# A change to a kernel

A Trainium2 kernel in raw Bass. Each change is traced through the code before it is run; then its result is given, and at the end why.

## The inputs

From the reference program:

~~~python
D_MODEL = 1024
BATCH = 1
SEQ = 256
DEPTH = 1
DEC_BATCH = 1
DEC_SEQ = 512
PAST_LEN = 128
GRID_W = 64
D_MIX = D_MODEL
D_ATTN = D_MIX // 2
D_CONV = D_MIX - D_ATTN
HEAD_DIM = 64
N_HEADS = D_ATTN // HEAD_DIM
NA_ROWS_MAX = 8
NA_COLS = 16
CONV_WIDTH = 31
N_GROUPS = 4
EXPERTS_PER_GROUP = 8
N_EXPERTS = N_GROUPS * EXPERTS_PER_GROUP
TOP_K = 2
D_EXPERT = D_MODEL // 2
MOE_BLOCK = 128
EPS = 1e-6
D_IN = 3 * D_ATTN + 2 * D_CONV
kernel_name = 'hymba_natten_conformer_hmoe_encoder'
_drawn_inputs = setup_inputs
def setup_inputs(seed: int = 0) -> dict:
    key = jax.random.key(seed)
    ks = jax.random.split(key, 24)
    f32 = jnp.float32
    nrm = lambda k, s, sc: jax.random.normal(k, s, f32) * sc
    return {
        'x_prompt': nrm(ks[0], (BATCH, SEQ, D_MODEL), 1.0),
        'x_sample': nrm(ks[1], (DEC_BATCH, DEC_SEQ, D_MODEL), 1.0),
        'norm1_g': 1.0 + nrm(ks[2], (DEPTH, D_MODEL), 0.02),
        'w_in': nrm(ks[3], (DEPTH, D_MODEL, D_IN), D_MODEL ** -0.5),
        'rpb': nrm(ks[4], (DEPTH, N_HEADS, 2 * NA_ROWS_MAX - 1, 2 * NA_COLS - 1), 0.1),
        'attn_out_g': 1.0 + nrm(ks[5], (DEPTH, D_ATTN), 0.02),
        'conv_w': nrm(ks[6], (DEPTH, CONV_WIDTH, D_CONV), CONV_WIDTH ** -0.5),
        'conv_b': nrm(ks[7], (DEPTH, D_CONV), 0.02),
        'conv_ln_g': 1.0 + nrm(ks[8], (DEPTH, D_CONV), 0.02),
        'conv_ln_b': nrm(ks[9], (DEPTH, D_CONV), 0.02),
        'conv_out_g': 1.0 + nrm(ks[10], (DEPTH, D_CONV), 0.02),
        'w_out': nrm(ks[11], (DEPTH, D_MIX, D_MODEL), D_MIX ** -0.5),
        'norm2_g': 1.0 + nrm(ks[12], (DEPTH, D_MODEL), 0.02),
        'w_group': nrm(ks[13], (DEPTH, D_MODEL, N_GROUPS), D_MODEL ** -0.5),
        'b_group': nrm(ks[14], (DEPTH, N_GROUPS), 0.01),
        'w_expert': nrm(ks[15], (DEPTH, N_GROUPS, D_MODEL, EXPERTS_PER_GROUP), D_MODEL ** -0.5),
        'b_expert': nrm(ks[16], (DEPTH, N_GROUPS, EXPERTS_PER_GROUP), 0.01),
        'w_e_gate': nrm(ks[17], (DEPTH, N_EXPERTS, D_MODEL, D_EXPERT), D_MODEL ** -0.5),
        'w_e_up': nrm(ks[18], (DEPTH, N_EXPERTS, D_MODEL, D_EXPERT), D_MODEL ** -0.5),
        'w_e_down': nrm(ks[19], (DEPTH, N_EXPERTS, D_EXPERT, D_MODEL), D_EXPERT ** -0.5),
        'final_g': 1.0 + nrm(ks[20], (D_MODEL,), 0.02),
    }
def setup_inputs(seed=0):
    import zlib
    import numpy as np
    out = dict(_drawn_inputs(seed))
    spreads = {}
    factors = {'conv_ln_g': 2.76,
     'conv_out_g': 2.671,
     'b_group': 15.766,
     'b_expert': 15.764,
     'final_g': 8.711,
     'attn_out_g': 4.898,
     'conv_ln_b': 5.516,
     'norm2_g': 3.916}
    for name, (base, spread) in spreads.items():
        noise = np.random.default_rng([zlib.crc32(name.encode()), seed]).standard_normal(out[name].shape)
        drawn = base * np.exp(spread * noise) if base else spread * noise
        out[name] = __import__('jax').numpy.asarray(drawn.astype(out[name].dtype))
    for name, factor in factors.items():
        out[name] = (out[name] * factor).astype(out[name].dtype)
    return out
~~~

## The kernel

This version passes the check below. Parts that the changes do not touch are left out, as marked.

~~~python
from contextlib import ExitStack
import numpy as np
import concourse.bass as bass
from concourse import mybir
ALU = mybir.AluOpType
ACT = mybir.ActivationFunctionType
F32 = mybir.dt.float32
I32 = mybir.dt.int32
U32 = mybir.dt.uint32
AX = mybir.AxisListType
P = 128
D = 1024
KD = D // P
GRID = 64
LS, LP = 512, 256
T = LS + LP
NT = T // P
NTS = LS // P
RS, RP = LS // GRID, LP // GRID
H, DH = 8, 64
DA = H * DH
JC = (D - DA) // P
TAPS = 31
HALO = TAPS // 2
EPS = 1e-6
NEG = -1e30
G, EG = 4, 8
E = G * EG
F = 512
KF = F // P
BLK = 64
MAXB = 2 * T // BLK + E
XROWS = -(-(MAXB + 1) * BLK // P) * P
ZERO_TILES = -(-XROWS // P // 8)
NR = G + E
MAXN = T // BLK
RPBW = 127
RPBROWS = 15
VARIANTS = [(RS, 16, 0, 0, 32), (RS, 16, 16, 8, 32), (RS, 16, 48, 32, 32), (RP, 32, 0, 0, 64), (RP, 32, 32, 0, 64)]
NV = len(VARIANTS)
VARIANT_OF = [0, 1, 1, 2, 3, 4]
KEYS_AT = [0, 64, 192, 256, LS, LS]
VALUES_AT = [(0, 2), (1, 3), (3, 5), (4, 6), (7, 8), (7, 8)]
STRIP_ROWS = [2 * v[0] - 1 for v in VARIANTS]
STRIP_SIZE = [v[1] * n * v[4] for v, n in zip(VARIANTS, STRIP_ROWS)]
STRIP_AT = [sum(STRIP_SIZE[:i]) for i in range(NV)]
STRIPS = sum(STRIP_SIZE)
V_N1, V_CW, V_CB, V_LG, V_LB, V_GO = 0, KD, KD + JC * TAPS, KD + JC * TAPS + JC, KD + JC * TAPS + 2 * JC, KD + JC * TAPS + 3 * JC
NVEC = V_GO + KD
CHUNKS = [("conv", 0), ("v", 0), ("v", 1), ("qk", 0), ("conv", 1), ("qk", 1), ("conv", 2), ("qk", 2), ("qk", 3), ("conv", 3)]
WBUFS = 3
OUT_CHUNKS = 4
def chunk_columns(kind, i):
    if kind == "conv":
        return 3 * DA + P * i, 3 * DA + (D - DA) + P * i
    if kind == "qk":
        return P * i, DA + P * i
    return 2 * DA + 2 * P * i, 2 * DA + 2 * P * i + P
def plan():
    order, att, taps, left, qk_done = [], 0, [], NATT, 0
    for c, (kind, i) in enumerate(CHUNKS):
        for g in range(NT if kind == "v" else 4):
            for half in range(2):
                order.append(("win", c, g, half))
                if att < min(NATT, 12 * qk_done):
                    order.append(("att", att))
                    att += 1
                for _ in range(3 if kind == "v" or g < 2 else 2):
                    if taps:
                        order.append(("tap", *taps.pop(0)))
# ... lines 71 to 82 left out
NATT = H * NT + 2
ORDER = plan()
def accumulation_groups():
    at, n = {}, 0
    for c, (kind, _) in enumerate(CHUNKS):
        for g in range(NT if kind == "v" else 4):
            at[c, g] = n
            n += 1
    return at
GROUP_AT = accumulation_groups()
RAW_AFTER = {3: (0, 1), 5: (2, 3), 7: (4,), 8: (5,), 9: (6,), 10: (7,)}
def taken_out():
    out, copies = {}, 0
    for (c, g), n in GROUP_AT.items():
        kind, i = CHUNKS[c]
        if kind == "conv":
            out[n] = ("sig" if g % 2 else "z", 2 * i + g // 2 + 1)
        else:
            copies += 1
            out[n] = ("copy", copies)
    return out
TAKEN_OUT = taken_out()
def copies_after(kind, i):
    c = CHUNKS.index((kind, i))
    return TAKEN_OUT[GROUP_AT[c, (NT if kind == "v" else 4) - 1]][1]
def arrivals():
    at, count = [], [0] * WBUFS
    for c in range(len(CHUNKS) + OUT_CHUNKS):
        count[c % WBUFS] += 32 if c < len(CHUNKS) else 16
        at.append(count[c % WBUFS])
    return at
WIN_TARGET = arrivals()
def encoder(nc, x_prompt, x_sample, w_in, rpb, vectors, w_out, norm2, router_w, router_b,
            w_gate, w_up, w_down, final_g, y_prompt, y_sample):
    strips = nc.dram_tensor("strips", (H, STRIPS), F32, kind="Internal").ap()
    rows = nc.dram_tensor("rows", (XROWS, D), F32, kind="Internal").ap()
    def rows_of(x_p, x_s, t):
        if t < NTS:
            n = P // RS
            return x_s[0].rearrange("(r c) d -> c r d", c=GRID)[n * t:n * t + n]
        n = P // RP
        return x_p[0].rearrange("(r c) d -> c r d", c=GRID)[n * (t - NTS):n * (t - NTS) + n]
    with ExitStack() as ctx:
        def sb(name, shape, dt=F32):
            return ctx.enter_context(nc.sbuf_tensor(name, shape, dt))
        def sem(name):
            return ctx.enter_context(nc.semaphore(name))
        ring = sb("ring", [P, 2, (2 * KD * F + KF * D)])
        slot0, slot1 = ring[:, 0, :], ring[:, 1, :]
        hT = slot1[:, 0:KD * T].rearrange("p (k n) -> p k n", k=KD)
        mT = hT
        wst = slot1[:, KD * T:].rearrange("p (b k n) -> p b k n", b=WBUFS, k=KD)
        qT = slot0[:, 0:4 * T].rearrange("p (j n) -> p j n", j=4)
        kT = slot0[:, 4 * T:8 * T].rearrange("p (j n) -> p j n", j=4)
        vals = slot0[:, 8 * T:8 * T + 9 * DA].rearrange("p (j n) -> p j n", j=9)
        mask = slot0[:, 8 * T + 9 * DA:8 * T + 9 * DA + NV * 256].rearrange("p (v n) -> p v n", v=NV)
        gate_w = [ring[:, s, 0:KD * F].rearrange("p (k f) -> p k f", k=KD) for s in range(2)]
        up_w = [ring[:, s, KD * F:2 * KD * F].rearrange("p (k f) -> p k f", k=KD) for s in range(2)]
        down_w = [ring[:, s, 2 * KD * F:].rearrange("p (k d) -> p k d", k=KF) for s in range(2)]
        gath = slot0[:, 0:4 * D].rearrange("p (b j d) -> p b j d", b=2, j=2)
        x = sb("x", [P, NT, D])
        ZW = HALO + LS + HALO + LP + HALO
        CW = ZW - 2 * HALO
        mid = sb("mid", [P, 2 * ZW + 2 * CW + JC * T + 4 * NV * 256])
        zpad = mid[:, 0:2 * ZW].rearrange("p (b n) -> p b n", b=2)
        conv = mid[:, 2 * ZW:2 * ZW + 2 * CW].rearrange("p (b n) -> p b n", b=2)
        o = 2 * ZW + 2 * CW
        conv_out = mid[:, o:o + JC * T].rearrange("p (j n) -> p j n", j=JC)
        zn = mid[:, o:o + NT * 512].rearrange("p (t n) -> p t n", t=NT)
        o += JC * T
        raw = mid[:, o:o + 2 * NV * 256].rearrange("p (b v n) -> p b v n", b=2, v=NV)
        bias = mid[:, o + 2 * NV * 256:].rearrange("p (b v n) -> p b v n", b=2, v=NV)
        h2 = mid[:, 0:NT * D].rearrange("p (t d) -> p t d", t=NT)
        h2T = mid[:, NT * D:NT * D + 2 * D].rearrange("p (b k n) -> p b k n", b=2, k=KD)
        xb = mid[0:BLK, 0:D]
        xT = mid[:, D:D + KD * BLK].rearrange("p (k n) -> p k n", k=KD)
        sG = mid[64:128, 2 * D:2 * D + F]
        hb = mid[0:BLK, 2 * D + F:2 * D + 2 * F]
        hbT = mid[:, 3 * D:3 * D + KF * BLK].rearrange("p (k n) -> p k n", k=KF)
        yb = mid[:, 3 * D + 512:4 * D]
        attn = sb("attn", [P, NT, DA])
        fin_g = attn[:, 0:2, :].rearrange("p a b -> p (a b)")
        scr = sb("scr", [P, 3 * D])
        xs = scr[:, 0:2 * D].rearrange("p (b d) -> p b d", b=2)
        junk = scr[:, 2 * D:3 * D]
        neg_s = scr[:, 0:512].rearrange("p (b n) -> p b n", b=2)
        prob = scr[:, 512:1024].rearrange("p (b n) -> p b n", b=2)
        probT = scr[:, 1024:1536].rearrange("p (b n) -> p b n", b=2)
        sig = scr[:, 1536:2048]
        sq = scr[:, 0:1024].rearrange("p (b n) -> p b n", b=2)
        n2 = sb("n2", [P, D])
        zeros = sb("zeros", [P, D])
        vec = sb("vec", [P, NVEC])
        wr = sb("wr", [P, KD, NR])
        br = sb("br", [P, NR])
        ident = sb("ident", [P, P])
        tri = sb("tri", [P, P])
        ones = sb("ones", [P, P])
        w8 = sb("w8", [P, EG])
        w4 = sb("w4", [P, G])
        thr = sb("thr", [P, MAXN - 1])
        half_neg = sb("half_neg", [P, NT])
        ss1 = sb("ss1", [P, NT]); r1 = sb("r1", [P, NT])
        ssa = sb("ssa", [P, NT]); ra = sb("ra", [P, NT])
        ssc = sb("ssc", [P, NT]); rc = sb("rc", [P, NT])
        ss2 = sb("ss2", [P, NT]); r2 = sb("r2", [P, NT])
        ssf = sb("ssf", [P, NT]); rf = sb("rf", [P, NT])
        bst = sb("bst", [P, NT, 6]); mv = sb("mv", [P, NT, 2]); rl = sb("rl", [P, NT])
        nmax = sb("nmax", [P, 2]); rsum = sb("rsum", [P, 2, NT]); rinv = sb("rinv", [P, 2, NT])
        lg = sb("lg", [P, NT, NR])
        g1 = sb("g1", [P, NT]); gd = sb("gd", [P, NT, G]); ge = sb("ge", [P, NT, G])
        gpi = sb("gpi", [P, NT]); gp = sb("gp", [P, NT])
        t4 = sb("t4", [P, NT, G]); t1 = sb("t1", [P, NT]); ohg = sb("ohg", [P, NT, G])
        es = sb("es", [P, NT, EG]); es2 = sb("es2", [P, NT, EG])
        m1 = sb("m1", [P, NT]); m2 = sb("m2", [P, NT]); t8 = sb("t8", [P, NT, EG])
        oh = sb("oh", [P, 2, NT, EG])
        dd = sb("dd", [P, NT]); ex = sb("ex", [P, NT]); gate1 = sb("gate1", [P, NT]); gate2 = sb("gate2", [P, NT])
        o = (NT + 2) * D
        el = mid[:, o:o + NT * E].rearrange("p (t g e) -> p t g e", t=NT, g=G)
        sel = mid[:, o + NT * E:o + 3 * NT * E].rearrange("p (j t e) -> p j t e", j=2, t=NT)
        both = mid[:, o + 3 * NT * E:o + 4 * NT * E].rearrange("p (t e) -> p t e", t=NT)
        pos = mid[:, o + 4 * NT * E:o + 5 * NT * E].rearrange("p (t e) -> p t e", t=NT)
        posd = mid[:, o + 5 * NT * E:o + 6 * NT * E].rearrange("p (t e) -> p t e", t=NT)
        cmpb = mid[:, o + 6 * NT * E:o + 6 * NT * E + E * (MAXN - 1)].rearrange("p (e n) -> p e n", e=E)
        cnt = sb("cnt", [P, E]); nblk = sb("nblk", [P, E])
        onesr = sb("onesr", [P, E]); endb = sb("endb", [P, E]); st64 = sb("st64", [P, E])
        destf = sb("destf", [P, 2, NT])
        dest = sb("dest", [P, 2, NT], U32)
        table = sb("table", [1, 3 * E], I32)
        ps = ctx.enter_context(nc.psum_tensor("ps", [P, 8, 512], F32))
        x_in = [sem(f"x_in{t}") for t in range(NT)]
        vec_in, small_in, n2_in, fin_in = sem("vec_in"), sem("small_in"), sem("n2_in"), sem("fin_in")
        win_in = [sem(f"win_in{b}") for b in range(WBUFS)]
        strip_out, raw_in = sem("strip_out"), [sem("raw_in0"), sem("raw_in1")]
        zero_out = sem("zero_out")
        consts = sem("consts")
        sq1, root1, xs_ready, xps, h_ready = sem("sq1"), sem("root1"), sem("xs_ready"), sem("xps"), sem("h_ready")
        win_done = sem("win_done")
        copy_done = sem("copy_done")
        sig_ready, z_done, conv_done = sem("sig_ready"), sem("z_done"), sem("conv_done")
        bias_ready, zeros_ready, ssc_ready = sem("bias_ready"), sem("zeros_ready"), sem("ssc_ready")
        s_done, neg_done, exp_done, pt_done, ptc_done, o_done, attn_done = (
            sem("s_done"), sem("neg_done"), sem("exp_done"), sem("pt_done"), sem("ptc_done"), sem("o_done"), sem("attn_done"))
        dch = sem("dch")
        pch = sem("pch")
        ct_done, stat_done, rootl, zn_ready, zt_done, silu_done, sq_ready, ssc_done, ssa_done, rootc, roota = (
            sem("ct_done"), sem("stat_done"), sem("rootl"), sem("zn_ready"), sem("zt_done"), sem("silu_done"),
            sem("sq_ready"), sem("ssc_done"), sem("ssa_done"), sem("rootc"), sem("roota"))
        at_done, mta_done = sem("at_done"), sem("mta_done")
        wout_scaled, wout_done, x2_done = sem("wout_scaled"), sem("wout_done"), sem("x2_done")
        sq2, root2, h2_ready, h2t_done, h2t_ready, lg_done = (
            sem("sq2"), sem("root2"), sem("h2_ready"), sem("h2t_done"), sem("h2t_ready"), sem("lg_done"))
        gd_ready, ge_ready, both_ready, rank_done, dd_ready, ex_ready, dest_ready, table_ready = (
            sem("gd_ready"), sem("ge_ready"), sem("both_ready"), sem("rank_done"), sem("dd_ready"), sem("ex_ready"),
            sem("dest_ready"), sem("table_ready"))
        scattered = sem("scattered")
        gu_in = [[sem(f"gu_in{s}{q}") for q in range(2)] for s in range(2)]
        dn_in = [[sem(f"dn_in{s}{q}") for q in range(2)] for s in range(2)]
        xb_in, xt_ps, xt_ready, gu_done, sg_ready, hb_ready, ht_ps, ht_ready, y_done, y_evac, y_out = (
            sem("xb_in"), sem("xt_ps"), sem("xt_ready"), sem("gu_done"), sem("sg_ready"), sem("hb_ready"),
            sem("ht_ps"), sem("ht_ready"), sem("y_done"), sem("y_evac"), sem("y_out"))
        pe_passed, pool_passed = sem("pe_passed"), sem("pool_passed")
        gath_in = [sem("gath_in0"), sem("gath_in1")]
        xf_done, sqf, rootf, fin_done, out_done = sem("xf_done"), sem("sqf"), sem("rootf"), sem("fin_done"), sem("out_done")
        block = ctx.enter_context(nc.Block())
        def columns(g):
            return g % 2, (slice(0, LS) if g < 2 else slice(LS, T)), (LS if g < 2 else LP)
        def scale_w_out(pool, n):
            c = len(CHUNKS) + n
            pool.wait_ge(win_in[c % WBUFS], WIN_TARGET[c])
            w = wst[:, c % WBUFS, :, :]
            nc.gpsimd.tensor_tensor(w, w, vec[:, V_GO:V_GO + KD].unsqueeze(2).to_broadcast([P, KD, 2 * P]),
                                    ALU.mult).then_inc(wout_scaled, 1)
        def logits(pe, t):
            pe.wait_ge(h2t_ready, t + 1)
            for k in range(KD):
                mm = pe.matmul(ps[:, 6, t * NR:(t + 1) * NR], h2T[:, t % 2, k, :], wr[:, k, :],
                               start=(k == 0), stop=(k == KD - 1))
            mm.then_inc(lg_done, 1)
        @block.sync
        def _(sp):
            def load_win(c):
                b = c % WBUFS
                if c >= WBUFS:
                    last = c - WBUFS
                    sp.wait_ge(win_done, GROUP_AT[last, (NT if CHUNKS[last][0] == "v" else 4) - 1] + 1)
                for sub, col in enumerate(chunk_columns(*CHUNKS[c])):
                    sp.dma_start(wst[:, b, :, sub * P:(sub + 1) * P],
                                 w_in[0, :, col:col + P].rearrange("(k p) n -> p k n", p=P)).then_inc(win_in[b], 16)
            def load_raw(h):
                for v, (R, nq, q0, k0, nk) in enumerate(VARIANTS):
                    src = bass.AP(strips.tensor, h * STRIPS + STRIP_AT[v] + (R - 1) * nk,
                                  [[STRIP_ROWS[v] * nk, nq], [-nk, R], [1, R * nk]])
                    sp.dma_start(raw[:, h % 2, v, :], src).then_inc(raw_in[h % 2], 16)
            for t in range(NT):
                sp.dma_start(x[:, t, :], rows_of(x_prompt, x_sample, t)).then_inc(x_in[t], 16)
                if t == 0:
                    sp.dma_start(vec[:], vectors).then_inc(vec_in, 16)
                if t == 2:
                    load_win(0)
            sp.dma_start(wr[:], router_w.rearrange("p (k n) -> p k n", k=KD)).then_inc(small_in, 16)
            sp.dma_start(br[:], bass.AP(router_b.tensor, 0, [[0, P], [1, NR]])).then_inc(small_in, 16)
            sp.dma_start(n2[:], bass.AP(norm2.tensor, 0, [[0, P], [1, D]])).then_inc(n2_in, 16)
            load_win(1)
            load_win(2)
            def heads_after(c):
                for h in RAW_AFTER.get(c, ()):
                    if h == 0:
                        sp.wait_ge(strip_out, 16 * H * NV)
                    if h >= 2:
                        sp.wait_ge(bias_ready, h - 1)
                    load_raw(h)
            for c in range(WBUFS, len(CHUNKS)):
                load_win(c)
                heads_after(c)
            for n in range(OUT_CHUNKS):
                c = len(CHUNKS) + n
                if n < WBUFS:
                    last = c - WBUFS
                    sp.wait_ge(win_done, GROUP_AT[last, 3] + 1)
                else:
                    sp.wait_ge(wout_done, NT * (n - WBUFS + 1))
                sp.dma_start(wst[:, c % WBUFS, :, :], w_out[0, :, 2 * P * n:2 * P * (n + 1)].rearrange(
                    "(k p) n -> p k n", p=P)).then_inc(win_in[c % WBUFS], 16)
                heads_after(c)
            def load_expert(e, s, gu_wait, dn_wait):
                if gu_wait is not None:
                    sp.wait_ge(gu_done, gu_wait)
                for q in range(2):
                    ks = slice(q * KD // 2, (q + 1) * KD // 2)
                    sp.dma_start(gate_w[s][:, ks, :], w_gate[0, bass.ds(e, 1)].rearrange(
                        "e (p k) f -> p (e k) f", p=P)[:, ks, :]).then_inc(gu_in[s][q], 16)
                    sp.dma_start(up_w[s][:, ks, :], w_up[0, bass.ds(e, 1)].rearrange(
                        "e (p k) f -> p (e k) f", p=P)[:, ks, :]).then_inc(gu_in[s][q], 16)
                if dn_wait is not None:
                    sp.wait_ge(y_done, dn_wait)
                for q in range(2):
                    ks = slice(q * KF // 2, (q + 1) * KF // 2)
                    sp.dma_start(down_w[s][:, ks, :], w_down[0, bass.ds(e, 1)].rearrange(
                        "e (p k) d -> p (e k) d", p=P)[:, ks, :]).then_inc(dn_in[s][q], 16)
            sp.wait_ge(o_done, H * NT)
            load_expert(0, 0, None, None)
            sp.wait_ge(wout_done, NT * OUT_CHUNKS)
            load_expert(1, 1, None, None)
            sp.wait_ge(table_ready, 1)
            with sp.Fori(1, E // 2) as i:
                for s in range(2):
                    end = sp.value_load(table[0:1, bass.ds(2 * i + (2 * E - 2 + s), 1)], min_val=1, max_val=MAXB)
                    load_expert(2 * i + s, s, end, end)
            sp.dma_start(fin_g, bass.AP(final_g.tensor, 0, [[0, P], [1, D]])).then_inc(fin_in, 16)
            for t in range(NT):
                sp.wait_ge(fin_done, t + 1)
                sp.dma_start(rows_of(y_prompt, y_sample, t), x[:, t, :]).then_inc(out_done, 16)
            sp.wait_ge(out_done, 16 * NT)
        @block.gpsimd
        def _(pool):
            n_link = [0]
            def link(ins):
                n_link[0] += 1
                ins.then_inc(pch, 1)
                pool.wait_ge(pch, n_link[0])
            link(nc.gpsimd.memset(ident[:], 0.0))
# ... lines 345 to 353 left out
            nc.gpsimd.iota(w4[:], [[-1, G]], base=G, channel_multiplier=0,
                           allow_small_or_imprecise_dtypes=True).then_inc(consts, 1)
            nc.gpsimd.iota(thr[:], [[BLK, MAXN - 1]], base=BLK, channel_multiplier=0,
                           allow_small_or_imprecise_dtypes=True).then_inc(consts, 1)
            nc.gpsimd.memset(onesr[:], 1.0).then_inc(consts, 1)
            def root(out, in_, scale, ready, n):
                link(nc.gpsimd.tensor_scalar(out, in_, scale, EPS, ALU.mult, ALU.add))
                nc.gpsimd.tensor_tensor(out, out, half_neg[:, 0:n], ALU.pow).then_inc(ready, 1)
# ... lines 362 to 365 left out
            link(nc.gpsimd.memset(mask[:], 0.0))
            for v, (R, nq, q0, k0, nk) in enumerate(VARIANTS):
                lo = mask[:, v, 0:(48 - k0) * R] if k0 + nk > 48 else mask[:, v, :]
                n = min(nk, 48 - k0)
# ... lines 370 to 378 left out
            for h in range(H):
                b = h % 2
                pool.wait_ge(raw_in[b], 16 * NV * (h // 2 + 1))
                if h >= 2:
                    pool.wait_ge(neg_done, NT * (h - 1))
# ... lines 384 to 400 left out
            for t in range(NT):
                pool.wait_ge(silu_done, JC * (t + 1))
                if t >= 2:
                    pool.wait_ge(ssc_done, t - 1)
# ... lines 405 to 416 left out
            for t in range(NT):
                for j in range(2):
                    pool.indirect_dma_start(
                        out=rows, out_offset=bass.IndirectOffsetOnAxis(ap=dest[:, j, t:t + 1], axis=0),
                        in_=h2[:, t, :], in_offset=None).then_inc(scattered, 16)
            pool.wait_ge(scattered, 16 * 2 * NT)
            pool.wait_ge(table_ready, 1)
            total = pool.value_load(table[0:1, 3 * E - 1:3 * E], min_val=E, max_val=MAXB)
            def load_rows(b):
                pool.dma_start(xb, rows[bass.ds(b * BLK, BLK), :]).then_inc(xb_in, 16)
            load_rows(0)
            with pool.Fori(0, total) as b:
                pool.wait_ge(xt_ps, b + 1)
                load_rows(b + 1)
                pool.wait_ge(y_evac, 2 * b + 3)
                pool.dma_start(rows[bass.ds(b * BLK, BLK), :].rearrange("p (h c) -> h p c", h=2), yb).then_inc(y_out, 16)
            pool.wait_ge(y_out, 16 * total)
            pool.wait_ge(xb_in, 16 * total + 16)
            pool.sem_inc(pool_passed, 1)
            for t in range(NT):
                if t >= 2:
                    pool.wait_ge(xf_done, t - 1)
                for j in range(2):
                    pool.indirect_dma_start(
                        out=gath[:, t % 2, j, :], out_offset=None, in_=rows,
                        in_offset=bass.IndirectOffsetOnAxis(ap=dest[:, j, t:t + 1], axis=0)).then_inc(gath_in[t % 2], 16)
                if t >= 1:
                    pool.wait_ge(sqf, t)
# ... lines 445 to 448 left out
        def _(pe):
# ... lines 450 to 477 left out
            def scores(u):
                h, t = divmod(u, NT)
                p0 = (h % 2) * DH
                if t == 0:
                    pe.wait_ge(copy_done, copies_after("qk", h // 2))
                if u >= 2:
                    pe.wait_ge(neg_done, u - 1)
                pe.matmul(ps[:, 2 + u % 2, 0:256], qT[p0:p0 + DH, h // 2, t * P:(t + 1) * P],
                          kT[p0:p0 + DH, h // 2, KEYS_AT[t]:KEYS_AT[t] + 256], start=True, stop=True).then_inc(s_done, 1)
            def turn(u):
                pe.wait_ge(exp_done, u + 1)
                if u >= 2:
                    pe.wait_ge(ptc_done, u - 1)
                for c in range(2):
                    mm = pe.transpose(ps[:, 4 + u % 2, c * P:(c + 1) * P], prob[:, u % 2, c * P:(c + 1) * P], ident[:])
                mm.then_inc(pt_done, 1)
            def values(u):
                h, t = divmod(u, NT)
                pe.wait_ge(ptc_done, u + 1)
                if u == 0:
                    pe.wait_ge(copy_done, copies_after("v", 1))
                if t == 0 and h >= 2:
                    pe.wait_ge(attn_done, h - 1)
                for c in range(2):
                    mm = pe.matmul(ps[:, 6 + h % 2, t * DH:(t + 1) * DH], probT[:, u % 2, c * P:(c + 1) * P],
                                   vals[:, VALUES_AT[t][c], h * DH:(h + 1) * DH], start=(c == 0), stop=(c == 1))
                mm.then_inc(o_done, 1)
            for what, *a in ORDER:
                if what == "win":
                    win(*a)
                elif what == "att":
# ... lines 509 to 513 left out
                    if k >= 2:
                        values(k - 2)
            pe.wait_ge(conv_done, JC)
            pe.wait_ge(copy_done, copies_after("qk", 3))
            pe.wait_ge(ptc_done, H * NT)
# ... lines 519 to 530 left out
            for t in range(NT):
                pe.wait_ge(zn_ready, t + 1)
                if t >= 2:
                    pe.wait_ge(silu_done, JC * (t - 1))
                for j in range(JC):
                    mm = pe.transpose(ps[:, 6 + t % 2, j * P:(j + 1) * P], zn[:, t, j * P:(j + 1) * P], ident[:])
# ... lines 537 to 544 left out
            for n in range(OUT_CHUNKS):
                c = len(CHUNKS) + n
                pe.wait_ge(wout_scaled, n + 1)
                for t in range(NT):
# ... lines 549 to 551 left out
                    for k in range(KD):
                        part = k // JC
                        mm = pe.matmul(ps[:, 2 + g % 2, part * 2 * P:(part + 1) * 2 * P], mT[:, k, t * P:(t + 1) * P],
                                       wst[:, c % WBUFS, k, :], start=(k % JC == 0), stop=(k % JC == JC - 1))
                    mm.then_inc(wout_done, 1)
            pe.wait_ge(x2_done, OUT_CHUNKS * NT)
            for t in range(NT):
                pe.wait_ge(h2_ready, t + 1)
                if t >= 2:
                    pe.wait_ge(h2t_ready, t - 1)
# ... lines 562 to 568 left out
            pe.wait_ge(both_ready, 1)
            for t in range(NT):
                for q in range(t + 1):
                    pe.matmul(ps[:, 0, t * E:(t + 1) * E], tri[:] if q == t else ones[:], both[:, q, :],
                              start=(q == 0), stop=(q == t))
            for t in range(NT):
                mm = pe.matmul(ps[:, 1, 0:E], ones[:], both[:, t, :], start=(t == 0), stop=(t == NT - 1))
            mm.then_inc(rank_done, 1)
            def turn_rows():
                for k in range(KD):
                    mm = pe.transpose(ps[:, 4, k * BLK:(k + 1) * BLK], xb[:, k:D:KD], ident[0:BLK, 0:BLK])
                mm.then_inc(xt_ps, 1)
            def expert_block(b, s, gu_target, dn_target):
                pe.wait_ge(xt_ready, b + 1)
                for k in range(KD):
                    if k % (KD // 2) == 0:
                        pe.wait_ge(gu_in[s][k // (KD // 2)], gu_target)
                    pe.matmul(ps[0:BLK, 0, :], xT[:, k, :], gate_w[s][:, k, :], start=(k == 0), stop=(k == KD - 1))
                    mm = pe.matmul(ps[BLK:2 * BLK, 1, :], xT[:, k, :], up_w[s][:, k, :],
                                   start=(k == 0), stop=(k == KD - 1))
                mm.then_inc(gu_done, 1)
                pe.wait_ge(xb_in, 16 * b + 32)
                pe.sem_inc(pe_passed, 1)
                turn_rows()
                pe.wait_ge(hb_ready, b + 1)
                pe.sem_inc(pe_passed, 1)
                for k in range(KF):
                    mm = pe.transpose(ps[:, 5, k * BLK:(k + 1) * BLK], hb[:, k:F:KF], ident[0:BLK, 0:BLK])
                mm.then_inc(ht_ps, 1)
                pe.wait_ge(ht_ready, b + 1)
                pe.wait_ge(y_evac, 2 * b + 1)
                for k in range(KF):
                    if k % (KF // 2) == 0:
                        pe.wait_ge(dn_in[s][k // (KF // 2)], dn_target)
                    pe.matmul(ps[0:BLK, 2, :], hbT[:, k, :], down_w[s][:, k, 0:512], start=(k == 0), stop=(k == KF - 1))
                    mm = pe.matmul(ps[BLK:2 * BLK, 3, :], hbT[:, k, :], down_w[s][:, k, 512:1024],
                                   start=(k == 0), stop=(k == KF - 1))
                mm.then_inc(y_done, 1)
            pe.wait_ge(table_ready, 1)
            pe.wait_ge(xb_in, 16)
            turn_rows()
            with pe.Fori(0, E // 2) as i:
                for s in range(2):
                    n = pe.value_load(table[0:1, bass.ds(2 * i + s, 1)], min_val=1, max_val=MAXN)
                    first = pe.value_load(table[0:1, bass.ds(2 * i + (E + s), 1)], min_val=0, max_val=MAXB - 1)
                    with pe.Fori(0, n) as j:
                        expert_block(first + j, s, 32 * i + 32, 16 * i + 16)
        @block.scalar
        def _(act):
            for h in range(H):
                for v, (R, nq, q0, k0, nk) in enumerate(VARIANTS):
                    first_row = RPBROWS // 2 - (R - 1)
                    src = bass.AP(rpb.tensor, (h * RPBROWS + first_row) * RPBW + RPBW // 2 + k0 - q0,
                                  [[RPBW, STRIP_ROWS[v]], [-1, nq], [1, nk]])
                    dst = strips[h, STRIP_AT[v]:STRIP_AT[v] + STRIP_SIZE[v]].rearrange(
                        "(c r k) -> r c k", c=nq, r=STRIP_ROWS[v])
                    act.dma_start(dst, src).then_inc(strip_out, 16)
                if h < NT:
                    act.wait_ge(x_in[h], 16)
# ... lines 628 to 630 left out
            def win(c, g, half):
# ... lines 632 to 636 left out
                if kind == "conv":
# ... lines 638 to 641 left out
                    nc.scalar.activation(sig[:, 0:size], ps[:, 1, 0:size], ACT.Sigmoid).then_inc(sig_ready, 1)
                elif kind == "qk":
                    sub, cols, size = columns(g)
                    nc.scalar.activation((kT if sub else qT)[:, i, cols], ps[:, n % 2, 0:size], ACT.Copy,
                                         scale=1.0 if sub else DH ** -0.5).then_inc(copy_done, 1)
                else:
                    cs = slice(2 * P * i, 2 * P * (i + 1))
                    src = ps[:, n % 2, 0:2 * P]
                    dst = vals[:, 2 * g, cs] if g < NTS else vals[:, 3 + g, cs]
# ... lines 651 to 655 left out
            def exponentials(u):
                h, t = divmod(u, NT)
                act.wait_ge(neg_done, u + 1)
                if u >= 2:
                    act.wait_ge(pt_done, u - 1)
                if t == 0 and h >= 2:
                    act.wait_ge(attn_done, h - 1)
                nc.scalar.activation(prob[:, u % 2, :], neg_s[:, u % 2, :], ACT.Exp, scale=-1.0,
                                     bias=nmax[:, u % 2:u % 2 + 1],
                                     accum_out=rsum[:, h % 2, t:t + 1]).then_inc(exp_done, 1)
            def turned(u):
                act.wait_ge(pt_done, u + 1)
                if u >= 2:
                    act.wait_ge(o_done, u - 1)
                nc.scalar.activation(probT[:, u % 2, :], ps[:, 4 + u % 2, 0:256], ACT.Copy).then_inc(ptc_done, 1)
# ... lines 671 to 685 left out
            for t in range(NT):
                act.wait_ge(at_done, t + 1)
                nc.scalar.activation(mT[:, 0:JC, t * P:(t + 1) * P],
                                     ps[:, 6 + t % 2, :].rearrange("p (j n) -> p j n", j=JC), ACT.Copy).then_inc(mta_done, 1)
            for t in range(NT):
                act.wait_ge(zt_done, t + 1)
# ... lines 692 to 712 left out
            total = act.value_load(table[0:1, 3 * E - 1:3 * E], min_val=E, max_val=MAXB)
            def expert_block(b, first):
                act.wait_ge(gu_done, b + 1)
                nc.scalar.activation(sG, ps[0:BLK, 0, :], ACT.Silu).then_inc(sg_ready, 1)
                act.wait_ge(ht_ps, b + 1)
                nc.scalar.activation(hbT.rearrange("p k n -> p (k n)"), ps[:, 5, 0:KF * BLK], ACT.Copy).then_inc(ht_ready, 1)
                act.wait_ge(y_done, b + 1)
                if not first:
                    act.wait_ge(y_out, 16 * b)
                nc.scalar.activation(yb[0:BLK, :], ps[0:BLK, 2, :], ACT.Copy).then_inc(y_evac, 1)
            expert_block(0, True)
            with act.Fori(1, total) as b:
# ... lines 725 to 731 left out
        def _(dve):
            n_link = [0]
            def link(ins):
                n_link[0] += 1
                ins.then_inc(dch, 1)
                dve.wait_ge(dch, n_link[0])
# ... lines 738 to 741 left out
            for t in range(NT + 1):
                if t < NT:
                    dve.wait_ge(root1, t + 1)
                    if t >= 2:
                        dve.wait_ge(xps, t - 1)
                    nc.vector.tensor_scalar(xs[:, t % 2, :], x[:, t, :], r1[:, t:t + 1], None, ALU.mult).then_inc(xs_ready, 1)
                if t >= 1:
                    q = t - 1
# ... lines 750 to 754 left out
            def glu(c, g, half):
                kind, i = CHUNKS[c]
                if kind != "conv" or g % 2 == 0 or half == 0:
                    return
                m = 2 * i + g // 2
                dve.wait_ge(sig_ready, m + 1)
                at, R, n = (HALO, RS, LS) if g < 2 else (HALO + LS + HALO, RP, LP)
                nc.vector.tensor_tensor(zpad[:, i % 2, at:at + n].rearrange("p (r c) -> p c r", c=GRID),
                                        ps[:, 0, 0:n].rearrange("p (c r) -> p c r", r=R),
                                        sig[:, 0:n].rearrange("p (c r) -> p c r", r=R), ALU.mult).then_inc(z_done, 1)
                dve.wait_ge(z_done, m + 1)
# ... lines 766 to 781 left out
            def shifted(u):
                h, t = divmod(u, NT)
                dve.wait_ge(s_done, u + 1)
                if t == 0:
                    dve.wait_ge(bias_ready, h + 1)
                if u >= 2:
                    dve.wait_ge(exp_done, u - 1)
                nc.vector.tensor_tensor_reduce(out=neg_s[:, u % 2, :], in0=ps[:, 2 + u % 2, 0:256],
                                               in1=bias[:, h % 2, VARIANT_OF[t], :], scale=-1.0, scalar=3e38,
                                               op0=ALU.add, op1=ALU.min,
                                               accum_out=nmax[:, u % 2:u % 2 + 1]).then_inc(neg_done, 1)
            def head_out(h):
                dve.wait_ge(o_done, NT * (h + 1))
                link(nc.vector.reciprocal(rinv[:, h % 2, :], rsum[:, h % 2, :]))
                nc.vector.tensor_tensor(attn[:, :, h * DH:(h + 1) * DH],
                                        ps[:, 6 + h % 2, 0:NT * DH].rearrange("p (t d) -> p t d", t=NT),
                                        rinv[:, h % 2, :].unsqueeze(2).to_broadcast([P, NT, DH]),
                                        ALU.mult).then_inc(attn_done, 1)
# ... lines 800 to 822 left out
            for n in range(OUT_CHUNKS):
                for t in range(NT):
                    g = n * NT + t
                    dve.wait_ge(wout_done, g + 1)
                    xn = x[:, t, 2 * P * n:2 * P * (n + 1)]
                    link(nc.vector.scalar_tensor_tensor(xn, ps[:, 2 + g % 2, 0:2 * P], ra[:, t:t + 1], xn, ALU.mult, ALU.add))
# ... lines 829 to 831 left out
            for t in range(NT):
                dve.wait_ge(root2, t + 1)
                nc.vector.scalar_tensor_tensor(h2[:, t, :], x[:, t, :], r2[:, t:t + 1], n2[:],
                                               ALU.mult, ALU.mult).then_inc(h2_ready, 1)
            dve.wait_ge(lg_done, NT)
            dve.wait_ge(small_in, 32)
            V = nc.vector
            def over(a, n):
                return a.unsqueeze(2).to_broadcast([P, NT, n])
            def same(a, shape):
                return a.unsqueeze(1).to_broadcast([P, NT, shape])
            def first_max(onehot, values, top, order, tmp, n):
                link(V.tensor_reduce(top, values, AX.X, ALU.max))
                link(V.tensor_tensor(tmp, values, over(top, n), ALU.is_equal))
                link(V.tensor_tensor(tmp, tmp, same(order, n), ALU.mult))
                link(V.tensor_reduce(t1[:], tmp, AX.X, ALU.max))
                link(V.tensor_tensor(onehot, tmp, over(t1[:], n), ALU.is_equal))
# ... lines 849 to 889 left out
            V.memset(t1[:], 0.0).then_inc(y_evac, 1)
            V.tensor_copy(table[0:1, 2 * E:3 * E], endb[0:1, :]).then_inc(table_ready, 1)
            dve.wait_ge(table_ready, 1)
            total = dve.value_load(table[0:1, 3 * E - 1:3 * E], min_val=E, max_val=MAXB)
            def rows_in(b):
                dve.wait_ge(xt_ps, b + 1)
                nc.vector.tensor_copy(xT.rearrange("p k n -> p (k n)"), ps[:, 4, :]).then_inc(xt_ready, 1)
            def expert_block(b, first):
                dve.wait_ge(sg_ready, b + 1)
                nc.vector.tensor_tensor(hb, ps[BLK:2 * BLK, 1, :], sG, ALU.mult).then_inc(hb_ready, 1)
                rows_in(b + 1)
                dve.wait_ge(y_done, b + 1)
                if not first:
                    dve.wait_ge(y_out, 16 * b)
                nc.vector.tensor_copy(yb[BLK:2 * BLK, :], ps[BLK:2 * BLK, 3, :]).then_inc(y_evac, 1)
            rows_in(0)
            expert_block(0, True)
            with dve.Fori(1, total) as b:
                expert_block(b, False)
            dve.wait_ge(fin_in, 16)
            for t in range(NT + 1):
                if t < NT:
# ... lines 912 to 920 left out
def kernel(x_prompt, x_sample, norm1_g, w_in, rpb, attn_out_g, conv_w, conv_b, conv_ln_g, conv_ln_b, conv_out_g,
# ... lines 922 to 924 left out
    def by_partition(a):
        return np.ascontiguousarray(np.asarray(a).reshape(-1, P).T)
# ... lines 927 to 941 left out
    for name, a in arrays.items():
        a = np.ascontiguousarray(a)
        ins["in_" + name] = a
        args.append(nc.dram_tensor("in_" + name, a.shape, mybir.dt.from_np(a.dtype), kind="ExternalInput").ap())
    for name, like in (("y_prompt", x_prompt), ("y_sample", x_sample)):
        args.append(nc.dram_tensor("out_" + name, np.shape(like), F32, kind="ExternalOutput").ap())
# ... lines 948 to 951 left out
~~~

## The check

Each version is built for the chip and then run in the instruction-level simulator with its race detector on. The run must end, and the outputs must be finite and agree with the reference within bounds. A version can fail by a data race, a semaphore race, a deadlock, NaN or inf, wrong values, a read of memory that it has not written, or a refusal by the build. The simulator fills memory that was never written with NaN and refuses most reads of bytes that still belong to an earlier tile.

## Change 1, to the kernel above

~~~diff
--- before.py
+++ after.py
@@ -34,6 +34,7 @@
 ZERO_TILES = -(-XROWS // P // 8)
 NR = G + E
 MAXN = T // BLK
+SLOTS = 3
 RPBW = 127
 RPBROWS = 15
 VARIANTS = [(RS, 16, 0, 0, 32), (RS, 16, 16, 8, 32), (RS, 16, 48, 32, 32), (RP, 32, 0, 0, 64), (RP, 32, 32, 0, 64)]
@@ -136,14 +137,14 @@
         kT = slot0[:, 4 * T:8 * T].rearrange("p (j n) -> p j n", j=4)
         vals = slot0[:, 8 * T:8 * T + 9 * DA].rearrange("p (j n) -> p j n", j=9)
         mask = slot0[:, 8 * T + 9 * DA:8 * T + 9 * DA + NV * 256].rearrange("p (v n) -> p v n", v=NV)
-        gate_w = [ring[:, s, 0:KD * F].rearrange("p (k f) -> p k f", k=KD) for s in range(2)]
-        up_w = [ring[:, s, KD * F:2 * KD * F].rearrange("p (k f) -> p k f", k=KD) for s in range(2)]
-        down_w = [ring[:, s, 2 * KD * F:].rearrange("p (k d) -> p k d", k=KF) for s in range(2)]
         gath = slot0[:, 0:4 * D].rearrange("p (b j d) -> p b j d", b=2, j=2)
         x = sb("x", [P, NT, D])
         ZW = HALO + LS + HALO + LP + HALO
         CW = ZW - 2 * HALO
-        mid = sb("mid", [P, 2 * ZW + 2 * CW + JC * T + 4 * NV * 256])
+        MID = 2 * ZW + 2 * CW + JC * T + 4 * NV * 256
+        big = sb("big", [P, MID + NT * DA + 3 * D])
+        mid, attn, scr = big[:, 0:MID], big[:, MID:MID + NT * DA], big[:, MID + NT * DA:]
+        attn = attn.rearrange("p (t n) -> p t n", t=NT)
         zpad = mid[:, 0:2 * ZW].rearrange("p (b n) -> p b n", b=2)
         conv = mid[:, 2 * ZW:2 * ZW + 2 * CW].rearrange("p (b n) -> p b n", b=2)
         o = 2 * ZW + 2 * CW
@@ -154,15 +155,19 @@
         bias = mid[:, o + 2 * NV * 256:].rearrange("p (b v n) -> p b v n", b=2, v=NV)
         h2 = mid[:, 0:NT * D].rearrange("p (t d) -> p t d", t=NT)
         h2T = mid[:, NT * D:NT * D + 2 * D].rearrange("p (b k n) -> p b k n", b=2, k=KD)
-        xb = mid[0:BLK, 0:D]
-        xT = mid[:, D:D + KD * BLK].rearrange("p (k n) -> p k n", k=KD)
-        sG = mid[64:128, 2 * D:2 * D + F]
-        hb = mid[0:BLK, 2 * D + F:2 * D + 2 * F]
-        hbT = mid[:, 3 * D:3 * D + KF * BLK].rearrange("p (k n) -> p k n", k=KF)
-        yb = mid[:, 3 * D + 512:4 * D]
-        attn = sb("attn", [P, NT, DA])
-        fin_g = attn[:, 0:2, :].rearrange("p a b -> p (a b)")
-        scr = sb("scr", [P, 3 * D])
+        slot2_gu, slot2_dn = big[:, (NT + 2) * D:(NT + 2) * D + 2 * KD * F], big[:, 0:KF * D]
+        gus = [slot0[:, 0:2 * KD * F], slot1[:, 0:2 * KD * F], slot2_gu]
+        dns = [slot0[:, 2 * KD * F:], slot1[:, 2 * KD * F:], slot2_dn]
+        gate_w = [g[:, 0:KD * F].rearrange("p (k f) -> p k f", k=KD) for g in gus]
+        up_w = [g[:, KD * F:].rearrange("p (k f) -> p k f", k=KD) for g in gus]
+        down_w = [d.rearrange("p (k d) -> p k d", k=KF) for d in dns]
+        o = KF * D
+        xb = big[0:BLK, o:o + D]
+        xT = big[:, o + D:o + D + KD * BLK].rearrange("p (k n) -> p k n", k=KD)
+        sG = big[64:128, o + 2 * D:o + 2 * D + F]
+        hb = big[0:BLK, o + 2 * D + F:o + 2 * D + 2 * F]
+        hbT = big[:, o + 3 * D:o + 3 * D + KF * BLK].rearrange("p (k n) -> p k n", k=KF)
+        yb = big[:, o + 3 * D + 512:o + 4 * D]
         xs = scr[:, 0:2 * D].rearrange("p (b d) -> p b d", b=2)
         junk = scr[:, 2 * D:3 * D]
         neg_s = scr[:, 0:512].rearrange("p (b n) -> p b n", b=2)
@@ -171,6 +176,7 @@
         sig = scr[:, 1536:2048]
         sq = scr[:, 0:1024].rearrange("p (b n) -> p b n", b=2)
         n2 = sb("n2", [P, D])
+        fin_g = n2[:]
         zeros = sb("zeros", [P, D])
         vec = sb("vec", [P, NVEC])
         wr = sb("wr", [P, KD, NR])
@@ -197,7 +203,7 @@
         m1 = sb("m1", [P, NT]); m2 = sb("m2", [P, NT]); t8 = sb("t8", [P, NT, EG])
         oh = sb("oh", [P, 2, NT, EG])
         dd = sb("dd", [P, NT]); ex = sb("ex", [P, NT]); gate1 = sb("gate1", [P, NT]); gate2 = sb("gate2", [P, NT])
-        o = (NT + 2) * D
+        o = NT * D
         el = mid[:, o:o + NT * E].rearrange("p (t g e) -> p t g e", t=NT, g=G)
         sel = mid[:, o + NT * E:o + 3 * NT * E].rearrange("p (j t e) -> p j t e", j=2, t=NT)
         both = mid[:, o + 3 * NT * E:o + 4 * NT * E].rearrange("p (t e) -> p t e", t=NT)
@@ -236,8 +242,8 @@
             sem("gd_ready"), sem("ge_ready"), sem("both_ready"), sem("rank_done"), sem("dd_ready"), sem("ex_ready"),
             sem("dest_ready"), sem("table_ready"))
         scattered = sem("scattered")
-        gu_in = [[sem(f"gu_in{s}{q}") for q in range(2)] for s in range(2)]
-        dn_in = [[sem(f"dn_in{s}{q}") for q in range(2)] for s in range(2)]
+        gu_in = [[sem(f"gu_in{s}{q}") for q in range(2)] for s in range(SLOTS)]
+        dn_in = [[sem(f"dn_in{s}{q}") for q in range(2)] for s in range(SLOTS)]
         xb_in, xt_ps, xt_ready, gu_done, sg_ready, hb_ready, ht_ps, ht_ready, y_done, y_evac, y_out = (
             sem("xb_in"), sem("xt_ps"), sem("xt_ready"), sem("gu_done"), sem("sg_ready"), sem("hb_ready"),
             sem("ht_ps"), sem("ht_ready"), sem("y_done"), sem("y_evac"), sem("y_out"))
@@ -305,31 +311,58 @@
                 sp.dma_start(wst[:, c % WBUFS, :, :], w_out[0, :, 2 * P * n:2 * P * (n + 1)].rearrange(
                     "(k p) n -> p k n", p=P)).then_inc(win_in[c % WBUFS], 16)
                 heads_after(c)
-            def load_expert(e, s, gu_wait, dn_wait):
-                if gu_wait is not None:
-                    sp.wait_ge(gu_done, gu_wait)
+            def load_gate_up(e, s):
                 for q in range(2):
                     ks = slice(q * KD // 2, (q + 1) * KD // 2)
                     sp.dma_start(gate_w[s][:, ks, :], w_gate[0, bass.ds(e, 1)].rearrange(
                         "e (p k) f -> p (e k) f", p=P)[:, ks, :]).then_inc(gu_in[s][q], 16)
                     sp.dma_start(up_w[s][:, ks, :], w_up[0, bass.ds(e, 1)].rearrange(
                         "e (p k) f -> p (e k) f", p=P)[:, ks, :]).then_inc(gu_in[s][q], 16)
-                if dn_wait is not None:
-                    sp.wait_ge(y_done, dn_wait)
+            def load_down(e, s):
                 for q in range(2):
                     ks = slice(q * KF // 2, (q + 1) * KF // 2)
                     sp.dma_start(down_w[s][:, ks, :], w_down[0, bass.ds(e, 1)].rearrange(
                         "e (p k) d -> p (e k) d", p=P)[:, ks, :]).then_inc(dn_in[s][q], 16)
+            def two_before(s, i, n):
+                if n < 2:
+                    s, i = (s - 1, i) if s else (SLOTS - 1, i - 1)
+                    sp.wait_ge(dn_in[s][n], 16 * i + 16)
+                elif n < 6:
+                    sp.wait_ge(gu_in[s][(n - 2) // 2], 32 * i + 16 * (n % 2 + 1))
+            def load_expert(i, s):
+                e = SLOTS * i + s
+                end = sp.value_load(table[0:1, bass.ds(e + (2 * E - SLOTS), 1)], min_val=1, max_val=MAXB)
+                sp.wait_ge(gu_done, end)
+                for q in range(2):
+                    ks = slice(q * KD // 2, (q + 1) * KD // 2)
+                    for n, (to, w) in enumerate(((gate_w, w_gate), (up_w, w_up))):
+                        two_before(s, i, 2 * q + n)
+                        sp.dma_start(to[s][:, ks, :], w[0, bass.ds(e, 1)].rearrange(
+                            "e (p k) f -> p (e k) f", p=P)[:, ks, :]).then_inc(gu_in[s][q], 16)
+                sp.wait_ge(y_done, end)
+                for q in range(2):
+                    ks = slice(q * KF // 2, (q + 1) * KF // 2)
+                    two_before(s, i, 4 + q)
+                    sp.dma_start(down_w[s][:, ks, :], w_down[0, bass.ds(e, 1)].rearrange(
+                        "e (p k) d -> p (e k) d", p=P)[:, ks, :]).then_inc(dn_in[s][q], 16)
             sp.wait_ge(o_done, H * NT)
-            load_expert(0, 0, None, None)
+            load_gate_up(0, 0)
+            load_down(0, 0)
+            sp.wait_ge(wout_done, 1)
+            load_gate_up(2, 2)
             sp.wait_ge(wout_done, NT * OUT_CHUNKS)
-            load_expert(1, 1, None, None)
+            load_gate_up(1, 1)
+            load_down(1, 1)
+            sp.wait_ge(scattered, 16 * 2 * NT)
+            load_down(2, 2)
+            sp.wait_ge(h2_ready, NT)
+            sp.dma_start(fin_g, bass.AP(final_g.tensor, 0, [[0, P], [1, D]])).then_inc(fin_in, 16)
             sp.wait_ge(table_ready, 1)
-            with sp.Fori(1, E // 2) as i:
-                for s in range(2):
-                    end = sp.value_load(table[0:1, bass.ds(2 * i + (2 * E - 2 + s), 1)], min_val=1, max_val=MAXB)
-                    load_expert(2 * i + s, s, end, end)
-            sp.dma_start(fin_g, bass.AP(final_g.tensor, 0, [[0, P], [1, D]])).then_inc(fin_in, 16)
+            with sp.Fori(1, E // SLOTS) as i:
+                for s in range(SLOTS):
+                    load_expert(i, s)
+            for e in range(E // SLOTS * SLOTS, E):
+                load_expert(e // SLOTS, e % SLOTS)
             for t in range(NT):
                 sp.wait_ge(fin_done, t + 1)
                 sp.dma_start(rows_of(y_prompt, y_sample, t), x[:, t, :]).then_inc(out_done, 16)
@@ -607,12 +640,16 @@
             pe.wait_ge(table_ready, 1)
             pe.wait_ge(xb_in, 16)
             turn_rows()
-            with pe.Fori(0, E // 2) as i:
-                for s in range(2):
-                    n = pe.value_load(table[0:1, bass.ds(2 * i + s, 1)], min_val=1, max_val=MAXN)
-                    first = pe.value_load(table[0:1, bass.ds(2 * i + (E + s), 1)], min_val=0, max_val=MAXB - 1)
-                    with pe.Fori(0, n) as j:
-                        expert_block(first + j, s, 32 * i + 32, 16 * i + 16)
+            def expert(e, s, gu_target, dn_target):
+                n = pe.value_load(table[0:1, bass.ds(e, 1)], min_val=1, max_val=MAXN)
+                first = pe.value_load(table[0:1, bass.ds(e + E, 1)], min_val=0, max_val=MAXB - 1)
+                with pe.Fori(0, n) as j:
+                    expert_block(first + j, s, gu_target, dn_target)
+            with pe.Fori(0, E // SLOTS) as i:
+                for s in range(SLOTS):
+                    expert(SLOTS * i + s, s, 32 * i + 32, 16 * i + 16)
+            for e in range(E // SLOTS * SLOTS, E):
+                expert(e, e % SLOTS, 32 * (e // SLOTS + 1), 16 * (e // SLOTS + 1))
         @block.scalar
         def _(act):
             for h in range(H):
~~~

### Trace

1. The hunks in order.
- `SLOTS = 3` is a new constant.
- `mid`, `attn` and `scr` become views of one tensor `big`. The weight views move to `gus` and `dns`.
- `slot2_gu` and `slot2_dn` are added. `xb`, `xT`, `sG`, `hb`, `hbT` and `yb` shift up by `KF * D`.
- `fin_g` becomes `n2[:]`.
- The router scratch origin goes from `(NT + 2) * D` to `NT * D`.
- `gu_in` and `dn_in` grow to three slots of two semaphores.
- SP: `load_gate_up`, `load_down`, `two_before`, a new `load_expert`, new prologue waits, the `fin_g` load moved earlier, a loop of three slots and a tail.
- PE: `expert` helper, loop of three, tail.

2. Sizes. ZW = 45 + 768 = 813 and CW = 783, so 2·ZW + 2·CW = 3192. MID = 3192 + 3072 + 5120 = 11384 words. `attn` is 11384..14456 and `scr` is 14456..17528. The three old tensors had the same total, so space does not grow. Four semaphores are added.

3. Slot 2 extents. `slot2_gu` is 8192..16384 and `slot2_dn` is 0..4096. Inside `slot2_gu` lie the tail of `raw` (6264..8824), `bias` (8824..11384), all of `attn`, and `scr[0:1928]`. `junk` starts at 14456 + 2048 = 16504, so it stays outside, and squares written there later do not collide.

4. Is `load_gate_up(2, 2)` after `sp.wait_ge(wout_done, 1)` too early? The first `wout_done` comes from a PE matmul issued after every score, turn and value matmul and after the transposes that raise `at_done`. The Trainium skill's TensorE page states that matmuls start and complete in program order. `bias` and `neg_s` are read for `neg_done` and `exp_done`, both behind those matmuls. `xs` and `sig` belong to the earlier phases. The square sum of `attn` (`ssa_done`) and the PE reads of `sq` sit in lines left out. This part stays unseen, and nothing printed breaks it.

5. `load_down(2, 2)` writes 0..4096, which is `h2[:, 0:4, :]`. It follows `sp.wait_ge(scattered, 16 * 2 * NT)` = 192, the full count of twelve scatters. Those follow `dest`, which DVE computes after `lg_done` NT, so the PE reads of `h2` are over too. Closed.

6. Moved block buffers: `xb` 4096..5120, `xT` 5120..5632, `sG` 6144..6656 on partitions 64..127, `hb` 6656..7168, `hbT` 7168..7424, `yb` 7680..8192. None meets `slot2_dn` or `slot2_gu`. `xb` loads after `scattered`, so `h2` is dead.

7. Router scratch is now 6144 + 1152 + 352 = 7648 at its end, over `h2T` (6144..8192). DVE enters the router after `dve.wait_ge(lg_done, NT)`, when PE has read `h2T` for the last time. It also overlaps `sG`, `hb` and `hbT`. `sG` is written after `gu_done`, which needs `table_ready`, the last router product. The PE read of `both` ends at `rank_done`, before the tables. The finer chain inside the router is left out.

8. `fin_g = n2[:]`. `n2` is read by the `h2` instructions, each raising `h2_ready`, and SP waits for `h2_ready` NT before the load. DVE still waits `fin_in` 16. The bytes are written before use and after the old reads.

9. Table indices. In `load_expert(i, s)`, e = 3i + s and the index is e + 61 = 64 + (e − 3), the end of the expert that last held the slot. First trip i = 1, s = 0: index 64, expert 0. Middle trip i = 5, s = 1: e = 16, index 77, expert 13. Tail e = 31: index 92, expert 28. PE reads e and e + 32. `E // SLOTS` = 10, loop i = 1..9, tail experts 30 and 31 with slots 0 and 1. The PE target in the tail is 32·11 = 352 for slot 0; eleven loads give 352. Slot and index agree.

10. Can SP deadlock? At `two_before` n = 0 with i = 1, s = 0, the pair becomes s = 2, i = 0, and the wait is `dn_in[2][0]` ≥ 16, filled by the prologue. For e = 30 it is `dn_in[2][0]` ≥ 16·9 + 16 = 160, and ten loads raise 160. Each such wait names a DMA already issued. `gu_done` and `y_done` ends belong to experts three back, whose weights are loaded. No cycle. These `dn_in` waits name one DMA per semaphore per round, and each is the full count so far.

11. The same function for n = 2..5 waits on `gu_in[s][(n - 2) // 2]` ≥ `32 * i + 16 * (n % 2 + 1)`. Take i = 1, s = 0, with `gu_in[0][0]` at 32 from the prologue. n = 0 issues the gate half with +16 on `gu_in[0][0]`. n = 1 waits only `dn_in[2][1]` ≥ 16, then issues the up half with +16 on the same semaphore. n = 2 then waits `gu_in[0][0]` ≥ 48, while both DMAs may be in flight and can bring the semaphore to 64.

12. Does anything order gate before up? Both go out from SP, with no wait on `gu_in[0][0]` between. The Trainium skill's DMA page says a DMA's semaphore counts up to 16 engines that finish independently, that completion is not FIFO per issuing engine, and that two DMAs in flight sharing one semaphore let a partial count be filled by the other. So 48 can be met by 16 from gate, by 8 + 8, or mostly by up. The wait has no single set of increments.

13. n = 3 waits for 64, the full count, and is unambiguous. n = 4 waits `gu_in[0][1]` ≥ 32 + 16 = 48 with both q = 1 DMAs possibly outstanding: the same defect. n = 5 waits 64. So two of the six waits per expert are partial, on every trip from expert 3 to 31.

14. Could it be harmless because the wait only throttles the queue? For data, yes: PE still waits the full `32 * i + 32`, so no weight is read early and no wrong value follows. The check also fails a wait that different increments can meet, whatever it guards. The printed waits of the base kernel use full counts: `small_in` 32, `strip_out` 16·H·NV, `scattered` 192, per-tile `x_in[t]`, `gath_in` by parity. None of them stops halfway between two unordered DMAs.

15. The end of the run. `gath` reuses slot 0 after `y_out` 16·total, when every block has finished with its weights, expert 30's included. No further fault there.

16. Weighing. Layout, indices, slot reuse and liveness close on the printed lines, apart from unseen readers such as that for `ssa` behind `wout_done` 1, a possible data race. The partial waits on `gu_in[s][q]` are present on every schedule from the first `load_expert`, with two unordered DMAs raising one semaphore. The forecast is a semaphore race reported at the `32 * i + 16` wait in `two_before`.

Verdict before the run: it fails with a semaphore race (chance of passing: 17 in 100).

### Result

The version failed with a semaphore race.

~~~text
SemaphoreRace: SP (I-4053) waits for semaphore $171 gu_in00 >= 48, which can be met by SP (I-203) (incremented it to 48) and also by SP (I-205) (incremented it to 64): on hardware the wait may pass after either.
~~~

## Trying a fix

Steps 11 to 13 found this fault: `gu_in00 >= 48` is the `n` = 2 wait of `two_before` for slot 0 at `i` = 1, and I-203 and I-205 are the gate and up loads that take it to 48 and 64. The `n` = 4 wait has the same slip; both need the full count.

~~~diff
--- before.py
+++ after.py
@@ -328,6 +328,6 @@
                     s, i = (s - 1, i) if s else (SLOTS - 1, i - 1)
                     sp.wait_ge(dn_in[s][n], 16 * i + 16)
-                elif n < 6:
-                    sp.wait_ge(gu_in[s][(n - 2) // 2], 32 * i + 16 * (n % 2 + 1))
+                elif n % 2 == 0:
+                    sp.wait_ge(gu_in[s][(n - 2) // 2], 32 * i + 32)
             def load_expert(i, s):
                 e = SLOTS * i + s
~~~

At `n` = 2 and `n` = 4 SP now waits for 64 on the first trip, which needs all of both loads, so no partial count remains. `n` = 3 and `n` = 5 then have one load ahead of them, so at most two weight loads stay in flight inside an expert. The loads waited for are already issued, so no deadlock arises. The remaining risk is a hidden data race behind `wout_done` 1, where the reader of `attn` for `ssa` is not printed. Chance of passing: 77 in 100.

The patched version passed the check.

The pass confirms that waiting for the full pair removes the race and that no hidden fault follows in the simulator; the patched version was not run on a chip. The patch cures the fault but adds more order than needed: the load at `n` = 2 now waits for the up load at `n` = 1 too, and `n` = 4 for that at `n` = 3. Those two overlaps are given up; the three slots stay.

## Why change 1 failed

A wait for part of a count is sound only if one set of increments can meet it. That is the check's rule, and the Trainium skill's DMA page supports it: completion is not FIFO per issuing engine, and DMAs in flight on one semaphore can fill each other's count. Before the change only PE waited on `gu_in`, always for the whole pair. By the code, a chip would lose only the exact throttle, since `gu_done` and `y_done` still guard slot reuse.

The trace in hindsight. The forecast before the run was right. Steps 11 and 12 decided it, and they hold. Step 14 counts `gath_in` among the printed waits, but the printed lines only raise it; its wait is in lines left out. Step 4 rested on left-out lines for the `ssa` reader and for the PE reads of `sq`, and step 7 left the router's inner chain open. The patched version changes only the waits in `two_before`, so its pass answers those doubts for the simulator. It does the same for the three-slot layout, the table indices and the early `fin_g` load.

To carry over. When a change adds a wait on a semaphore, even one that only limits how many DMAs are in flight, check whether its target is a partial count that two unordered DMAs, both issued before the wait, can meet; a target fit for the full pair does not make the halfway value sound.
